# A change to a kernel

A Trainium2 kernel in raw Bass. Each change is traced through the code before it is run; then its result is given, and at the end why.

## The inputs

From the reference program:

~~~python
D_MODEL = 1024
BATCH = 1
SEQ = 512
DEPTH = 1
DEC_BATCH = 1
DEC_SEQ = 32
PAST_LEN = 512
CHUNK = 64
Q_BLOCK = 128
EPS = 1e-6
NEG = -1e30
H_A = 8
DK_A = 64
DV_A = 2 * DK_A
H_B = 8
DK_B = 64
DV_B = 64
N_BUCKETS = 32
MAX_DIST = 128
N_BRANCH = 2
N_KEYS = 128
N_EXPERTS = N_KEYS * N_KEYS
PEER_HEADS = 8
PEER_TOPK = 16
D_QUERY = 256
PEER_BLOCK = 256
QA_W = H_A * 2 * DK_A
KA_W = H_A * 2 * DK_A
VA_W = H_A * DV_A
QB_W = H_B * DK_B
KB_W = H_B * DK_B
VB_W = H_B * DV_B
F_W = H_B
G_W = N_BRANCH * D_MODEL
PROJ_WIDTH = QA_W + KA_W + VA_W + QB_W + KB_W + VB_W + F_W + G_W
kernel_name = "diff_fox_peer_streaming_encoder_step"
_drawn_inputs = setup_inputs
def setup_inputs(seed: int = 0) -> dict:
    key = jax.random.key(seed)
    ks = jax.random.split(key, 26)
    f32 = jnp.float32
    def nrm(k, shape, scale):
        return jax.random.normal(k, shape, f32) * scale
    return {
        "x_prompt": nrm(ks[0], (BATCH, SEQ, D_MODEL), 1.0),
        "x_sample": nrm(ks[1], (DEC_BATCH, DEC_SEQ, D_MODEL), 1.0),
        "cache_a_k": nrm(ks[2], (DEPTH, DEC_BATCH, PAST_LEN, H_A, 2, DK_A), 1.0),
        "cache_a_v": nrm(ks[3], (DEPTH, DEC_BATCH, PAST_LEN, H_A, DV_A), 1.0),
        "cache_b_k": nrm(ks[4], (DEPTH, DEC_BATCH, PAST_LEN, H_B, DK_B), 1.0),
        "cache_b_v": nrm(ks[5], (DEPTH, DEC_BATCH, PAST_LEN, H_B, DV_B), 1.0),
        "cache_b_logf": jax.nn.log_sigmoid(3.0 + nrm(ks[6], (DEPTH, DEC_BATCH, PAST_LEN, H_B), 0.5)),
        "rel_bias": nrm(ks[7], (N_BUCKETS, H_A), 0.5),
        "w_in": nrm(ks[8], (DEPTH, D_MODEL, PROJ_WIDTH), D_MODEL ** -0.5),
        "b_f": 3.0 + nrm(ks[9], (DEPTH, H_B), 0.5),
        "lam_q1": nrm(ks[10], (DEPTH, DK_A), 0.1),
        "lam_k1": nrm(ks[11], (DEPTH, DK_A), 0.1),
        "lam_q2": nrm(ks[12], (DEPTH, DK_A), 0.1),
        "lam_k2": nrm(ks[13], (DEPTH, DK_A), 0.1),
        "subln_g": 1.0 + nrm(ks[14], (DEPTH, DV_A), 0.05),
        "w_pa": nrm(ks[15], (DEPTH, VA_W, D_MODEL), VA_W ** -0.5),
        "w_pb": nrm(ks[16], (DEPTH, VB_W, D_MODEL), VB_W ** -0.5),
        "w_o": nrm(ks[17], (DEPTH, D_MODEL, D_MODEL), D_MODEL ** -0.5),
        "norm1_g": 1.0 + nrm(ks[18], (DEPTH, D_MODEL), 0.05),
        "norm2_g": 1.0 + nrm(ks[19], (DEPTH, D_MODEL), 0.05),
        "peer_wq": nrm(ks[20], (DEPTH, D_MODEL, PEER_HEADS * D_QUERY), D_MODEL ** -0.5),
        "peer_subkeys": nrm(ks[21], (DEPTH, PEER_HEADS, 2, N_KEYS, D_QUERY // 2), (D_QUERY // 2) ** -0.5),
        "peer_u": nrm(ks[22], (DEPTH, N_EXPERTS, D_MODEL), D_MODEL ** -0.5),
        "peer_v": nrm(ks[23], (DEPTH, N_EXPERTS, D_MODEL), PEER_HEADS ** -0.5),
        "final_g": 1.0 + nrm(ks[24], (D_MODEL,), 0.05),
    }
def setup_inputs(seed=0):
    import zlib
    import numpy as np
    out = dict(_drawn_inputs(seed))
    spreads = {}
    factors = {'cache_b_logf': 4.621, 'lam_q1': 6.36}
    for name, (base, spread) in spreads.items():
        noise = np.random.default_rng([zlib.crc32(name.encode()), seed]).standard_normal(out[name].shape)
        drawn = base * np.exp(spread * noise) if base else spread * noise
        out[name] = __import__('jax').numpy.asarray(drawn.astype(out[name].dtype))
    for name, factor in factors.items():
        out[name] = (out[name] * factor).astype(out[name].dtype)
    return out
~~~

## The kernel

This version passes the check below. Parts that the changes do not touch are left out, as marked.

~~~python
import math
from contextlib import ExitStack
import concourse.bass as bass
import numpy as np
from concourse import mybir
F32 = mybir.dt.float32
I32 = mybir.dt.int32
U32 = mybir.dt.uint32
ALU = mybir.AluOpType
ACT = mybir.ActivationFunctionType
AX = mybir.AxisListType
P = 128
D = 1024
KT = D // P
SEQ = 512
DEC = 32
PAST = 512
NTOK = SEQ + DEC
TILES = 5
HEADS = 8
DKA = 64
DVA = 128
DVB = 64
N_BUCKETS = 32
# ... lines 25 to 29 left out
TOPK = 16
SLOTS = HEADS * TOPK
N_KEYS = 128
PC = 16
CW = 256
WBUFS = 3
RING = 6
BLOCK = 4
DIAGS = 3
STAGES = 3
QK_SCALE = DKA ** -0.5
REL = 384
QA, KA, VA, QB, KB, VB, FL, GL = 0, 1024, 2048, 3072, 3584, 4096, 4608, 4616
PROJ = [("f", FL, 0)]
PROJ += [("qa", QA + c, c // P) for c in range(0, 1024, CW)]
# ... lines 45 to 55 stand in the diff
    return P * (t + 1) if t < TILES - 1 else NTOK
STEPS = [[v] for v in range(8)] + [[v, v + 1] for v in range(8, 16, 2)]
ATTEND, NORM_O, TURN_O = 1, 1 + len(STEPS) + 2, 2 + len(STEPS) + 2
YPROJ = TURN_O + 1
OPROJ = YPROJ + 4
NORM_X = OPROJ + 2
TURN_X = NORM_X + 1
QPROJ = TURN_X + 1
# ... lines 64 to 76 stand in the diff
        return [("pa", CW * (p - YPROJ)), ("pb", CW * (p - YPROJ))]
    if OPROJ <= p < NORM_X:
        return [("o", CW * (2 * (p - OPROJ) + j)) for j in range(2)]
    if QPROJ <= p < SCORE:
        return [("wq", CW * (2 * (p - QPROJ) + j)) for j in range(2)]
# ... lines 82 to 124 stand in the diff
    count, out = [0] * WBUFS, []
    for n, (kind, _) in enumerate(WEIGHTS):
        count[n % WBUFS] += 32 if kind == "f" else 16
# ... lines 128 to 134 left out
def bucket_table():
    half, exact = N_BUCKETS // 2, N_BUCKETS // 4
# ... lines 137 to 152 left out
def build(nc, d):
    with ExitStack() as ctx:
        def sb(name, shape, dt=F32):
            return ctx.enter_context(nc.sbuf_tensor(name, shape, dt))
        def sem(name):
            return ctx.enter_context(nc.semaphore(name))
        def psum(name, n):
# ... lines 160 to 166 stand in the diff
        va = sb("va", [P, TILES, HEADS * DVA])
        vb = sb("vb", [P, TILES, HEADS * DVB])
        wbuf = sb("wbuf", [P, WBUFS, KT, CW])
        bias = sb("bias", [P, HEADS, 2 * P])
        x2 = sb("x2", [P, D])
# ... lines 172 to 174 left out
        ident = sb("ident", [P, P])
# ... lines 176 to 178 left out
        colg1 = sb("colg1", [P, KT])
        colsub = sb("colsub", [P, 1])
        lams = sb("lams", [P, 8])
# ... lines 182 to 188 stand in the diff
        lfs = sb("lfs", [16, DEC])
        foxq = x2[0:16, :].rearrange("p (h q) -> p h q", h=HEADS)
        idx = sb("idx", [P, 2, SLOTS], I32)
# ... lines 192 to 200 left out
        sst = sb("sst", [P, 16])
        sstat = sb("sstat", [P, 16])
        newton = sb("newton", [P, 8])
        F = sb("F", [P, 6272])
# ... lines 205 to 210 left out
        gates = F[:, 3072:5120].rearrange("p (k q) -> p k q", k=16)
# ... lines 212 to 224 left out
        pos2 = F[:, 6016:6144].bitcast(U32)
        pa_u = F[:, 2048:2176].bitcast(U32)
# ... lines 227 to 238 stand in the diff
        rbb = ring_all[0:N_BUCKETS, 0:1024].rearrange("p (h q) -> p h q", h=HEADS)
        rb = ring_all[0:N_BUCKETS, 1024:1032]
# ... lines 241 to 249 stand in the diff
        w_landed = [sem(f"w_landed{i}") for i in range(WBUFS)]
        w_used = sem("w_used")
        x_landed = [sem(f"x_landed{t}") for t in range(TILES)]
        small_landed = sem("small_landed")
        hot_landed = sem("hot_landed")
        zeroed = sem("zeroed")
# ... lines 256 to 262 stand in the diff
        x_normed = sem("x_normed")
        h_turned = sem("h_turned")
        h_stored = sem("h_stored")
# ... lines 266 to 268 left out
        skew_saved = [sem("skew_saved0"), sem("skew_saved1")]
        bias_landed = sem("bias_landed")
# ... lines 271 to 277 stand in the diff
        clogf_landed = sem("clogf_landed")
        lam_exp = sem("lam_exp")
# ... lines 280 to 282 left out
        scored = sem("scored")
# ... lines 284 to 294 left out
        gates_landed = sem("gates_landed")
# ... lines 296 to 309 left out
        route_ready = sem("route_ready")
# ... lines 311 to 323 left out
        summed = sem("summed")
        y_saved = sem("y_saved")
# ... lines 326 to 339 stand in the diff
            return slice(P * t, P * t + rows_of(t))
# ... lines 341 to 347 stand in the diff
        def _(sp):
            sp.dma_start(hot, d["hot"]).then_inc(hot_landed, 16)
            sp.dma_start(rb, d["rel_bias"]).then_inc(hot_landed, 16)
            with nc.allow_non_contiguous_dma(reason="short rows"):
                for r in range(2):
                    sp.dma_start(bfcol[8 * r:8 * r + 8, :], d["b_f"].rearrange("o h -> h o")).then_inc(small_landed, 16)
                sp.dma_start(colg1[:, :], d["norm1_g"][0].rearrange("(k p) -> p k", p=P)).then_inc(small_landed, 16)
                sp.dma_start(colsub[:, :], d["subln_g"].rearrange("o p -> p o")).then_inc(small_landed, 16)
            sp.dma_start(decay[:, :], d["decay"]).then_inc(small_landed, 16)
            for n, name in enumerate(("lam_q1", "lam_k1", "lam_q2", "lam_k2")):
                sp.dma_start(lamw[:, n * DKA:(n + 1) * DKA], d[name].broadcast_to([P, DKA])).then_inc(small_landed, 16)
            sp.dma_start(g2row[:, :], d["norm2_g"].broadcast_to([P, D])).then_inc(small_landed, 16)
            sp.dma_start(gfrow[:, :], d["final_g"].rearrange("(o n) -> o n", o=1).broadcast_to([P, D])).then_inc(small_landed, 16)
            matrices = {"pa": d["w_pa"], "pb": d["w_pb"], "o": d["w_o"], "wq": d["peer_wq"]}
            for n, (kind, col) in enumerate(WEIGHTS):
                if n >= WBUFS:
                    sp.wait_ge(w_used, n - WBUFS + 1)
                wb, landed = wbuf[:, n % WBUFS], w_landed[n % WBUFS]
# ... lines 366 to 377 left out
        def _(pool):
# ... lines 379 to 393 left out
            def gather(k, a, slot, waits):
                for who, value in waits:
                    pool.wait_ge(who, value)
                if waits:
                    pool.sem_inc(slot_free, 1)
# ... lines 399 to 402 left out
            def experts(t, b):
                s0 = SLOTS * t + BLOCK * b
                q = s0 // BLOCK
# ... lines 406 to 411 stand in the diff
                    pool.wait_ge(dotted, s0 - BLOCK * (STAGES - 1))
                nc.gpsimd.tensor_copy(stage[:, a, :], idx[:, t % 2, BLOCK * b:BLOCK * b + BLOCK]).then_inc(staged[a], 1)
# ... lines 414 to 447 left out
        def _(act):
            steps = [0]
            def step(ins):
                steps[0] += 1
                ins.then_inc(act_step, 1)
                act.wait_ge(act_step, steps[0])
            norms = [0]
            sums = [0]
            def rms_sum(junk, src, n, col):
                sums[0] += 1
                nc.scalar.activation(junk, src, ACT.Square, accum_out=sst[0:n, col:col + 1]).then_inc(ssq_sum, 1)
            def rms_root_(n, a, b):
# ... lines 460 to 466 stand in the diff
                    act.wait_ge(skew_saved[h % 2], 16 * (h // 2))
                nc.scalar.activation(toep[:, h % 2, :], (pt, po)[h % 2][:, 0:REL],
                                     ACT.Copy).then_inc(toep_copied, 1)
# ... lines 470 to 474 left out
            nc.scalar.activation(lams[:, 2:4], lams[:, 0:2], ACT.Exp).then_inc(lam_exp, 1)
            for s in skew_saved:
                act.wait_ge(s, 16 * (HEADS // 2))
# ... lines 478 to 548 stand in the diff
                act.dma_start(d["o_va"][0:SEQ, :].rearrange("(k p) n -> p k n", p=P), va[:, 0:4, :]).then_inc(kv_saved, 16)
                act.dma_start(d["o_va"][SEQ:NTOK, :], va[0:DEC, 4, :]).then_inc(kv_saved, 16)
                act.dma_start(d["o_vb"][0:SEQ, :].rearrange("(k p) n -> p k n", p=P), vb[:, 0:4, :]).then_inc(kv_saved, 16)
                act.dma_start(d["o_vb"][SEQ:NTOK, :], vb[0:DEC, 4, :]).then_inc(kv_saved, 16)
            def load_cache():
                act.wait_ge(pv_done, 16 * (TILES - 1))
                act.wait_ge(route_ready, TILES - 1)
                act.wait_ge(kv_saved, 16 * 6)
                for r in range(2):
                    act.dma_start(flog[8 * r:8 * r + 8, 0:PAST], d["clfT"]).then_inc(clogf_landed, 16)
                act.dma_start(kaT[:, :, 0:PAST], d["ckaT"].rearrange("(k p) n -> p k n", p=P)).then_inc(cache_landed, 16)
                act.dma_start(kbT[:, :, 0:PAST], d["ckbT"].rearrange("(k p) n -> p k n", p=P)).then_inc(cache_landed, 16)
                act.dma_start(va[:, 0:4, :], d["cva"].rearrange("(k p) n -> p k n", p=P)).then_inc(cache_landed, 16)
                act.dma_start(vb[:, 0:4, :], d["cvb"].rearrange("(k p) n -> p k n", p=P)).then_inc(cache_landed, 16)
            def attend(t, s):
                nq, nk = rows_of(t), keys_of(t)
                for u in STEPS[s - 1] if 1 <= s <= len(STEPS) else ():
# ... lines 566 to 569 left out
                    if nk % P:
                        nc.scalar.activation(aT[0:nk % P, u % 2, full * nq:full * nq + nq],
                                             pt[0:nk % P, full * nq:full * nq + nq], ACT.Copy
# ... lines 573 to 582 stand in the diff
                        if n >= 4:
                            m = n - 4
                            act.wait_ge(turned, 16 * t + (m // 2 if m < 16 else m - 8) + 1)
                        nc.scalar.activation(prob[0:nq, n % 4, 0:nk], score_bank(t, n)[0:nq, 0:nk], ACT.Exp,
                                             bias=nmax[0:nq, n:n + 1], accum_out=rsum[0:nq, n:n + 1]
                                             ).then_inc(exped, 1)
            def turn_o(t, j):
                nq = rows_of(t)
                bank = po if j == 1 else pt
                act.wait_ge(o_turned, 3 * t + j + 1)
                src = bank[:, 0:4 * nq].rearrange("p (k q) -> p k q", k=4)
                if j == 0:
                    nc.scalar.activation(obT[:, :, 0:nq], src, ACT.Copy).then_inc(oT_stored, 1)
                else:
                    nc.scalar.activation(oaT[:, 4 * j - 4:4 * j, 0:nq], src, ACT.Copy,
# ... lines 598 to 605 stand in the diff
                    rms_root_(nq, 0, 8)
# ... lines 607 to 613 stand in the diff
                elif p == NORM_X:
                    act.wait_ge(x2_stored, 4 * t + 4)
# ... lines 616 to 619 left out
                elif p == TURN_X:
                    for half, bank in enumerate((pt, po)):
                        act.wait_ge(xb_turned, 2 * t + half + 1)
# ... lines 623 to 650 left out
            def experts(t, b):
# ... lines 652 to 661 left out
            def finish(t):
                nq = rows_of(t)
                act.wait_ge(summed, t + 1)
                act.wait_ge(dotted, SLOTS * t + slots_of(t))
                rms_sum(xb[0:nq, t % 2, :], acc[0:nq, :], nq, 8)
                rms_root_(nq, 8, 9)
# ... lines 668 to 674 stand in the diff
                elif what == "experts_loop":
# ... lines 676 to 682 stand in the diff
            act.wait_ge(y_saved, 16 * TILES)
        @block.tensor
        def _(pe):
            item = [0]
            def next_w():
                n = item[0]
                pe.wait_ge(w_landed[n % WBUFS], LANDED[n])
                item[0] += 1
                return wbuf[:, n % WBUFS]
            pe.wait_ge(consts, 7)
            pe.wait_ge(rb_spread, 1)
            for h in range(HEADS):
                if h >= 2:
                    pe.wait_ge(toep_copied, h - 1)
                nc.tensor.matmul((pt if h % 2 == 0 else po)[:, 0:REL], rbb[:, h, :], hot, start=True, stop=True
# ... lines 698 to 754 stand in the diff
                    if n < 16:
                        h, m = n // 2, n % 2
                        half = slice(64 * m, 64 * m + 64)
                        q, kk = qaT[half, h, cols], kaT[half, h, :]
                    else:
                        h = n - 16
                        half = slice(64 * (h % 2), 64 * (h % 2) + 64)
# ... lines 762 to 936 left out
            def experts(t, b):
# ... lines 938 to 945 left out
            def experts_loop(t):
                experts(t, 0)
                blocks = slots_of(t) // BLOCK
                with pe.Fori(0, (blocks - 2) // STAGES) as i:
                    for m in range(STAGES):
                        for k in range(BLOCK - 1):
                            s = SLOTS * t + BLOCK * (m + 1) + k
# ... lines 953 to 959 stand in the diff
                elif what == "experts_loop":
                    experts_loop(t)
        @block.vector
        def _(dve):
            steps = [0]
            def step(ins):
                steps[0] += 1
                ins.then_inc(dve_step, 1)
                dve.wait_ge(dve_step, steps[0])
            norms = [0]
            sums = [0]
            def rms_mean(n, a, b, width, from_act=True):
                if from_act:
                    sums[0] += 1
                    dve.wait_ge(ssq_sum, sums[0])
                nc.vector.tensor_scalar(sst[0:n, a:b], sst[0:n, a:b], 1.0 / width, EPS, ALU.mult, ALU.add
                                        ).then_inc(ssq_mean, 1)
            def rms_invert(n, a, b):
                norms[0] += 1
                dve.wait_ge(rms_root, norms[0])
                r, t = sstat[0:n, a:b], newton[0:n, 0:b - a]
                step(nc.vector.reciprocal(r, r))
                step(nc.vector.tensor_tensor(t, r, r, ALU.mult))
# ... lines 983 to 990 stand in the diff
            dve.wait_ge(small_landed, 16 * 11)
            for j in range(2):
                a = lamw[:, 2 * j * DKA:(2 * j + 1) * DKA]
                nc.vector.tensor_tensor_reduce(out=a, in0=a, in1=lamw[:, (2 * j + 1) * DKA:(2 * j + 2) * DKA],
                                               scale=1.0, scalar=0.0, op0=ALU.mult, op1=ALU.add,
# ... lines 996 to 999 left out
            neglam = lams[:, 5:6]
# ... lines 1001 to 1037 stand in the diff
                    step(nc.vector.memset(ones16, 1.0))
# ... lines 1039 to 1048 stand in the diff
                nq, nk = rows_of(t), keys_of(t)
                if s == 0:
# ... lines 1051 to 1254 left out
            def finish(t):
                nq = rows_of(t)
                rms_mean(nq, 8, 9, D)
                rms_invert(nq, 8, 9)
# ... lines 1259 to 1265 stand in the diff
                elif what == "experts_loop":
                    experts_loop(t)
                elif what == "finish":
                    finish(t)
_OUTS = [("o_y", (NTOK, D)), ("o_kaT", (1024, NTOK)), ("o_kbT", (512, NTOK)), ("o_va", (NTOK, 1024)),
# ... lines 1271 to 1292 left out
    y, kaT, kbT, va, vb, lfT = (r[name] for name, _ in _OUTS)
# ... lines 1294 to 1301 left out
~~~

## The check

Each version is built for the chip and then run in the instruction-level simulator with its race detector on. The run must end, and the outputs must be finite and agree with the reference within bounds. A version can fail by a data race, a semaphore race, a deadlock, NaN or inf, wrong values, a read of memory that it has not written, or a refusal by the build. The simulator fills memory that was never written with NaN and refuses most reads of bytes that still belong to an earlier tile.

## Change 1, to the kernel above

~~~diff
--- before.py
+++ after.py
@@ -45,11 +45,13 @@
 PROJ += [("ka", KA + c, c // P) for c in range(0, 1024, CW)]
 PROJ += [("qb", QB + c, c // P) for c in range(0, 512, CW)]
 PROJ += [("kb", KB + c, c // P) for c in range(0, 512, CW)]
-PROJ += [("g", GL + c, c // P) for c in range(0, 2048, CW)]
 PROJ += [("va", VA + c, c) for c in range(0, 1024, CW)]
 PROJ += [("vb", VB + c, c) for c in range(0, 512, CW)]
-GROUPS = [(0,), (1, 2), (3, 4)]
+PROJ += [("g", GL + c, c // P) for c in range(0, 2048, CW)]
 CHUNKS = len(PROJ)
+GROUPS = [(0,), (1, 2, 3, 4)]
+ZSTAGES = 4
+FINISHED = 3
 def rows_of(t):
     return P if t < TILES - 1 else DEC
 def keys_of(t):
@@ -64,13 +66,12 @@
 SCORE = QPROJ + 4
 TOP = SCORE + 1
 PIECES = TOP + 11
-LOAD_X, NORM_H, TURN_H, CHUNK0 = 0, 1, 2, 3
 def score_tasks(v):
     return (2 * v, 2 * v + 1) if v < 8 else (v + 8,)
 def weight_items(event):
     what, i, p = event
     if what == "project":
-        return [PROJ[p - CHUNK0][:2]] if p >= CHUNK0 else []
+        return [PROJ[p][:2]]
     if what != "front":
         return []
     if YPROJ <= p < OPROJ:
@@ -82,43 +83,65 @@
     return [("sk", 0)] if p == SCORE else []
 def weight_of(event):
     what, i, p = event
-    if what == "project":
-        return 4.0 if p < CHUNK0 else 0.7 + 0.026 * cols_of_group(i)
     if p == 0:
-        return 12.0 if i == TILES - 1 else 0.1
+        return 12.0 if i == TILES - 1 else 4.0
     if ATTEND <= p < NORM_O:
         return 3.0 + 0.8 * min(i, 3)
     return {NORM_O: 4.0, TURN_O: 4.0, NORM_X: 3.0, TURN_X: 3.0, PIECES - 1: 2.0}.get(p, 6.5)
+def wait_of(p):
+    if ATTEND <= p < NORM_O or p >= TOP:
+        return 5.0
+    return 3.0 if p in (NORM_O, TURN_O, NORM_X, TURN_X) else 0.5
+def spread(todo, cost, turns):
+    total, done, n, out = sum(map(cost, todo)), 0.0, 0, []
+    for b in range(turns):
+        part = []
+        while n < len(todo) and (b == turns - 1 or done < total * (b + 1) / turns):
+            part.append(todo[n])
+            done += cost(todo[n])
+            n += 1
+        out.append(part)
+    return out
 def make_plan():
-    def ahead(t):
-        g = [i for i, group in enumerate(GROUPS) if group[0] == t]
-        return ([("project", g[0], p) for p in range(CHUNK0 + CHUNKS)] if g else []) + \
-            [("front", t, p) for p in range(PIECES)]
-    plan = ahead(0)
+    plan = [("load_x", 0, 0), ("load_x", 1, 0), ("norm_h", 0, 0), ("turn_h", 0, 0)]
+    norms = [(what, t, 0) for t in range(1, TILES) for what in ("norm_h", "turn_h", "load_x") if t + 1 < TILES or what != "load_x"]
+    chunks = [("project", 0, i) for i in range(CHUNKS)]
+    for n, part in enumerate(spread(chunks, lambda e: 1.0, len(norms))):
+        plan += part + [norms[n]]
+    fronts = [("front", 0, p) for p in range(PIECES)]
+    total, done, n = sum(wait_of(p) for p in range(PIECES)), 0.0, 0
+    for event in fronts:
+        plan.append(event)
+        done += wait_of(event[2])
+        while n < CHUNKS and (event is fronts[-1] or n < CHUNKS * done / total):
+            plan.append(("project", 1, n))
+            n += 1
     for t in range(TILES - 1):
-        todo = ahead(t + 1)
-        total, done, n = sum(map(weight_of, todo)), 0.0, 0
+        parts = spread([("front", t + 1, p) for p in range(PIECES)], weight_of, SLOTS // BLOCK - FINISHED)
         for b in range(SLOTS // BLOCK):
             plan.append(("experts", t, b))
-            while n < len(todo) and (b == SLOTS // BLOCK - 1 or done < total * (b + 1) / (SLOTS // BLOCK)):
-                plan.append(todo[n])
-                done += weight_of(todo[n])
-                n += 1
+            plan += parts[b] if b < len(parts) else []
         if t == TILES - 2:
             plan.append(("pack", t + 1, 0))
         plan.append(("finish", t, 0))
     return plan + [("experts_loop", TILES - 1, 0), ("finish", TILES - 1, 0)]
 def cols_of_group(g):
     return sum(rows_of(t) for t in GROUPS[g])
-def proj_tasks(kind, g):
-    return len(GROUPS[g]) if kind in ("va", "vb") else 1
-Z_BEFORE = {}
-_n = 0
+def units_of(g, i):
+    kind = PROJ[i][0]
+    if kind == "f":
+        return [(0,)]
+    if kind in ("va", "vb"):
+        return [GROUPS[g][j:j + 2] for j in range(0, len(GROUPS[g]), 2)]
+    return [(0, 1)] if 2 * cols_of_group(g) <= 512 else [(0,), (1,)]
+UNITS, SAVES = {}, {}
+_n = _m = 0
 for _g in range(len(GROUPS)):
-    for _i, (_kind, _, _) in enumerate(PROJ):
-        Z_BEFORE[_g, _i] = _n
-        _n += proj_tasks(_kind, _g)
-    Z_BEFORE[_g, CHUNKS] = _n
+    for _i in range(CHUNKS):
+        UNITS[_g, _i], SAVES[_g, _i] = _n, _m
+        _n += len(units_of(_g, _i))
+        _m += len(units_of(_g, _i)) if PROJ[_i][0] in ("qa", "qb", "g") else 0
+    UNITS[_g, CHUNKS], SAVES[_g, CHUNKS] = _n, _m
 PLAN = make_plan()
 WEIGHTS = [item for event in PLAN for item in weight_items(event)]
 def landed_counts():
@@ -160,7 +183,7 @@
             return ctx.enter_context(nc.psum_tensor(name, [P, n], F32))
         ring_all = sb("ring", [P, RING * 2 * D])
         ring = ring_all[:, :].rearrange("p (r n) -> p r n", r=RING)
-        qT = sb("qT", [P, 12, 2 * P])
+        qT = sb("qT", [P, 12, P])
         qaT, qbT = qT[:, 0:8, :], qT[:, 8:12, :]
         kaT = sb("kaT", [P, 8, NTOK])
         kbT = sb("kbT", [P, 4, NTOK])
@@ -182,7 +205,7 @@
         decay = sb("decay", [16, 12])
         bfcol = sb("bfcol", [16, 1])
         ckey = sb("ckey", [16, NTOK])
-        cqry = sb("cqry", [16, 2 * P])
+        cqry = sb("cqry", [16, NTOK])
         carry = sb("carry", [16, 1])
         vsum = sb("vsum", [P, D])
         coefd = sb("coefd", [P, 1])
@@ -227,12 +250,6 @@
         pb_u = F[:, 2176:2304].bitcast(U32)
         pab = F[:, 2304:2560].rearrange("p (b s) -> p b s", b=2)
         e12 = F[:, 2560:2816].rearrange("p (b s) -> p b s", b=2)
-        hT = F[:, 0:2048].rearrange("p (k n) -> p k n", k=KT)
-        hT_flat = F[:, 0:2048]
-        xin = F[:, 2048:4096].rearrange("p (t n) -> p t n", t=2)
-        gstage = F[:, 4096:5120].rearrange("p (b n) -> p b n", b=2)
-        fx = F[0:16, 2048:2304]
-        fe = F[0:16, 2304:2560]
         flog = F[0:16, 2560:2560 + NTOK]
         ones16 = F[0:16, 3136:3136 + NTOK]
         cscan = F[0:16, 3712:3712 + NTOK]
@@ -241,9 +258,20 @@
         hot = ring_all[0:N_BUCKETS, 1056:1056 + REL]
         toep = ring_all[:, 1536:2304].rearrange("p (b n) -> p b n", b=2)
         lamw = ring_all[:, 2304:2304 + 4 * DKA]
+        most = max(cols_of_group(g) for g in range(len(GROUPS)))
+        fx, fe, flog_g, ones_g, cscan_g = (ring_all[0:16, i * most:(i + 1) * most] for i in range(5))
+        h0 = 2560
+        hT = []
+        for g in range(len(GROUPS)):
+            n = cols_of_group(g)
+            hT.append(ring_all[:, h0:h0 + KT * n].rearrange("p (k n) -> p k n", k=KT))
+            h0 += KT * n
+        xin = ring_all[:, h0:h0 + 2 * D].rearrange("p (b n) -> p b n", b=2)
+        zstage = ring_all[:, h0 + 2 * D:h0 + 2 * D + ZSTAGES * most].rearrange("p (b n) -> p b n", b=ZSTAGES)
         ps_all = psum("ps", 1024)
         ps = [ps_all[:, 0:512], ps_all[:, 512:1024]]
-        pz = [psum("pz0", 512), psum("pz1", 512)]
+        pz_all = psum("pz", 1024)
+        pz = [pz_all[:, 0:512], pz_all[:, 512:1024]]
         pt = psum("pt", 512)
         po = psum("po", 512)
         acc = psum("acc", 1024)
@@ -256,7 +284,6 @@
         consts = sem("consts")
         dve_step = sem("dve_step")
         act_step = sem("act_step")
-        sst_cleared = sem("sst_cleared")
         ssq_sum = sem("ssq_sum")
         ssq_mean = sem("ssq_mean")
         rms_root = sem("rms_root")
@@ -271,7 +298,8 @@
         bias_ready = sem("bias_ready")
         z_mm = sem("z_mm")
         z_stored = sem("z_stored")
-        gate_saved = [sem("gate_saved0"), sem("gate_saved1")]
+        z_saved = [sem(f"z_saved{b}") for b in range(ZSTAGES)]
+        q_landed = sem("q_landed")
         flog_parts = sem("flog_parts")
         flog_ready = sem("flog_ready")
         decay_ready = sem("decay_ready")
@@ -326,14 +354,15 @@
         kv_saved = sem("kv_saved")
         logf_saved = sem("logf_saved")
         skew = nc.dram_tensor("skew", (HEADS, P * (REL + 1)), F32, kind="Internal").ap()
-        gT = nc.dram_tensor("gT", (2 * D, NTOK), F32, kind="Internal").ap()
-        gT_t = gT.rearrange("(k p) n -> p k n", p=P)
+        zT = nc.dram_tensor("zT", (1536 + 2 * D, NTOK), F32, kind="Internal").ap()
+        zT_t = zT.rearrange("(k p) n -> p k n", p=P)
+        z_first = {"qa": 0, "qb": 8, "g": 12}
         block = ctx.enter_context(nc.Block())
         def group_of(t):
             return next(g for g, group in enumerate(GROUPS) if t in group)
         def group_cols(g):
             return slice(P * GROUPS[g][0], P * GROUPS[g][0] + cols_of_group(g))
-        def q_cols(t):
+        def h_cols(t):
             c0 = P * (t - GROUPS[group_of(t)][0])
             return slice(c0, c0 + rows_of(t))
         def tile_cols(t):
@@ -341,7 +370,14 @@
         def x_rows(t):
             return d["x_prompt"][0, P * t:P * t + P, :] if t < 4 else d["x_sample"][0, :, :]
         def score_bank(t, n):
-            return ps[n % 2] if t < TILES - 1 else ps_all
+            if t == TILES - 1:
+                return (ps_all, pz_all)[n % 2]
+            return (ps + pz)[n % score_banks(t)]
+        def score_banks(t):
+            return 4 if 0 < t < TILES - 1 else 2
+        def wait_saved(engine, g):
+            for b in range(ZSTAGES):
+                engine.wait_ge(z_saved[b], 16 * ((SAVES[g, CHUNKS] + ZSTAGES - 1 - b) // ZSTAGES))
         def slots_of(t):
             return SLOTS if t < 4 else SLOTS // 4
         @block.sync
@@ -406,6 +442,10 @@
                 a = q % STAGES
                 if b == 0:
                     pool.wait_ge(route_ready, t + 1)
+                    if t == 0:
+                        pool.wait_ge(z_mm, UNITS[len(GROUPS) - 1, CHUNKS])
+                        pool.wait_ge(logf_saved, 16 * len(GROUPS))
+                        wait_saved(pool, len(GROUPS) - 1)
                     if t == TILES - 1:
                         pool.wait_ge(packed, 16 * 9)
                 if q >= STAGES:
@@ -460,7 +500,6 @@
                 norms[0] += 1
                 act.wait_ge(ssq_mean, norms[0])
                 nc.scalar.activation(sstat[0:n, a:b], sst[0:n, a:b], ACT.Sqrt).then_inc(rms_root, 1)
-            act.wait_ge(sst_cleared, 1)
             for h in range(HEADS):
                 act.wait_ge(toep_mm, h + 1)
                 if h >= 2:
@@ -478,71 +517,71 @@
             for h in range(HEADS):
                 act.dma_start(bias[:, h, :], skew[h, 0:P * REL].rearrange("(p l) -> p l", l=REL)
                               [:, P - 1:P - 1 + 2 * P]).then_inc(bias_landed, 16)
-            gate_n = [0]
-            def project(g, p):
+            def load_x(t, _):
+                if t >= 2:
+                    act.wait_ge(h_turned, 2 * (t - 2) + 2)
+                act.dma_start(xin[0:rows_of(t), t % 2, :], x_rows(t)).then_inc(x_landed[t], 16)
+            def norm_h(t, _):
+                r = rows_of(t)
+                act.wait_ge(x_landed[t], 16)
+                if t:
+                    act.wait_ge(ssq_sum, sums[0])
+                rms_sum(x2[0:r, :], xin[0:r, t % 2, :], r, t)
+                rms_root_(r, t, t + 1)
+            def turn_h(t, _):
+                r = rows_of(t)
+                for half, bank in enumerate((pt, po)):
+                    act.wait_ge(h_turned, 2 * t + half + 1)
+                    for k in range(4):
+                        f = 4 * half + k
+                        nc.scalar.activation(hT[group_of(t)][:, f, h_cols(t)], bank[:, k * r:(k + 1) * r],
+                                             ACT.Copy, scale=colg1[:, f:f + 1]).then_inc(h_stored, 1)
+            def project(g, i):
                 n = cols_of_group(g)
-                tiles = GROUPS[g]
-                if p == LOAD_X:
-                    if g:
-                        act.wait_ge(route_ready, tiles[0])
-                        act.wait_ge(logf_saved, 16 * g)
-                    for j, t in enumerate(tiles):
-                        act.dma_start(xin[0:rows_of(t), j, :], x_rows(t)).then_inc(x_landed[t], 16)
-                elif p == NORM_H:
-                    for j, t in enumerate(tiles):
-                        act.wait_ge(x_landed[t], 16)
-                        r = rows_of(t)
-                        if j:
-                            act.wait_ge(ssq_sum, sums[0])
-                        rms_sum(hT_flat[0:r, 0:D], xin[0:r, j, :], r, 0 + j)
-                    rms_root_(P, 0, len(tiles))
-                elif p == TURN_H:
-                    for j, t in enumerate(tiles):
-                        r = rows_of(t)
-                        for half in range(2):
-                            act.wait_ge(h_turned, 2 * t + half + 1)
-                            for k in range(4):
-                                f = 4 * half + k
-                                nc.scalar.activation(hT[:, f, q_cols(t)], pz[half][:, k * r:(k + 1) * r],
-                                                     ACT.Copy, scale=colg1[:, f:f + 1]).then_inc(h_stored, 1)
-                else:
-                    chunk(g, p - CHUNK0, n)
-            def chunk(g, i, n):
                 kind, col, f0 = PROJ[i]
-                bank = pz[i % 2]
-                if kind == "g" and gate_n[0] >= 2:
-                    act.wait_ge(gate_saved[gate_n[0] % 2], 16 * (gate_n[0] // 2))
-                act.wait_ge(z_mm, CHUNKS * g + i + 1)
-                pair = bank[:, 0:2 * n].rearrange("p (j n) -> p j n", j=2)
-                if kind == "f":
-                    step(nc.scalar.activation(fx[:, 0:n], bank[0:16, 0:n], ACT.Identity, bias=bfcol[:, 0:1]))
-                    step(nc.scalar.activation(fe[:, 0:n], fx[:, 0:n], ACT.Abs))
-                    step(nc.scalar.activation(fe[:, 0:n], fe[:, 0:n], ACT.Exp, scale=-1.0))
-                    nc.scalar.activation(fe[:, 0:n], fe[:, 0:n], ACT.Ln, bias=1.0).then_inc(z_stored, 1)
-                elif kind in ("va", "vb"):
-                    dst = va if kind == "va" else vb
-                    for j, t in enumerate(GROUPS[g]):
-                        r = rows_of(t)
-                        nc.scalar.activation(dst[0:r, t, f0:f0 + CW], bank[0:r, j * CW:(j + 1) * CW], ACT.Copy
-                                             ).then_inc(z_stored, 1)
-                elif kind == "g":
-                    b = gate_n[0] % 2
-                    dst = gstage[:, b, 0:2 * n].rearrange("p (j n) -> p j n", j=2)
-                    nc.scalar.activation(dst, pair, ACT.Sigmoid).then_inc(z_stored, 1)
-                    act.wait_ge(z_stored, Z_BEFORE[g, i + 1])
-                    act.dma_start(gT_t[:, f0:f0 + 2, group_cols(g)], dst).then_inc(gate_saved[b], 16)
-                    gate_n[0] += 1
-                else:
-                    dst = {"qa": qaT, "ka": kaT, "qb": qbT, "kb": kbT}[kind]
-                    cc = slice(0, n) if kind[0] == "q" else group_cols(g)
-                    nc.scalar.activation(dst[:, f0:f0 + 2, cc], pair, ACT.Copy,
-                                         scale=QK_SCALE if kind[0] == "q" else 1.0).then_inc(z_stored, 1)
-                if i == CHUNKS - 1:
+                for m, unit in enumerate(units_of(g, i)):
+                    z = UNITS[g, i] + m
+                    bank = pz[z % 2]
+                    act.wait_ge(z_mm, z + 1)
+                    if kind == "f":
+                        if g:
+                            act.wait_ge(flog_ready, g)
+                        step(nc.scalar.activation(fx[:, 0:n], bank[0:16, 0:n], ACT.Identity, bias=bfcol[:, 0:1]))
+                        step(nc.scalar.activation(fe[:, 0:n], fx[:, 0:n], ACT.Abs))
+                        step(nc.scalar.activation(fe[:, 0:n], fe[:, 0:n], ACT.Exp, scale=-1.0))
+                        last = nc.scalar.activation(fe[:, 0:n], fe[:, 0:n], ACT.Ln, bias=1.0)
+                    elif kind in ("va", "vb"):
+                        dst = va if kind == "va" else vb
+                        for j, t in enumerate(unit):
+                            r = rows_of(t)
+                            last = nc.scalar.activation(dst[0:r, t, f0:f0 + CW], bank[0:r, j * CW:(j + 1) * CW],
+                                                        ACT.Copy)
+                    else:
+                        pair = bank[:, 0:len(unit) * n].rearrange("p (j n) -> p j n", j=len(unit))
+                        f = slice(f0 + unit[0], f0 + unit[0] + len(unit))
+                        if kind in ("ka", "kb"):
+                            dst = {"ka": kaT, "kb": kbT}[kind][:, f, group_cols(g)]
+                            last = nc.scalar.activation(dst, pair, ACT.Copy)
+                        else:
+                            b, turn = (SAVES[g, i] + m) % ZSTAGES, (SAVES[g, i] + m) // ZSTAGES
+                            if turn:
+                                act.wait_ge(z_saved[b], 16 * turn)
+                            dst = zstage[:, b, 0:len(unit) * n].rearrange("p (j n) -> p j n", j=len(unit))
+                            if kind == "g":
+                                last = nc.scalar.activation(dst, pair, ACT.Sigmoid)
+                            else:
+                                last = nc.scalar.activation(dst, pair, ACT.Copy, scale=QK_SCALE)
+                    last.then_inc(z_stored, 1)
+                    if kind in z_first:
+                        act.wait_ge(z_stored, z + 1)
+                        k0 = z_first[kind] + f.start
+                        act.dma_start(zT_t[:, k0:k0 + len(unit), group_cols(g)], dst).then_inc(z_saved[b], 16)
+                if i == 3:
                     act.wait_ge(flog_ready, g + 1)
-                    act.dma_start(d["o_lfT"][:, group_cols(g)], flog[0:8, 0:n]).then_inc(logf_saved, 16)
-                    act.wait_ge(z_stored, Z_BEFORE[g, CHUNKS])
-                    if g == len(GROUPS) - 1:
-                        save_kv()
+                    act.dma_start(d["o_lfT"][:, group_cols(g)], flog_g[0:8, 0:n]).then_inc(logf_saved, 16)
+                if i == CHUNKS - 1 and g == len(GROUPS) - 1:
+                    act.wait_ge(z_stored, UNITS[g, CHUNKS])
+                    save_kv()
             def save_kv():
                 act.dma_start(d["o_kaT"].rearrange("(k p) n -> p k n", p=P), kaT[:, :, :]).then_inc(kv_saved, 16)
                 act.dma_start(d["o_kbT"].rearrange("(k p) n -> p k n", p=P), kbT[:, :, :]).then_inc(kv_saved, 16)
@@ -573,10 +612,6 @@
                                              ).then_inc(tail_stored, 1)
                     nc.scalar.activation(aT[:, u % 2, 0:full * nq], pt[:, 0:full * nq], ACT.Copy
                                          ).then_inc(turn_stored, 1)
-                if s == 0 and t in [group[0] for group in GROUPS]:
-                    for b in range(2):
-                        act.wait_ge(gate_saved[b], 16 * (gate_n[0] // 2))
-                    act.wait_ge(logf_saved, 16 * (group_of(t) + 1))
                 for v in STEPS[s] if s < len(STEPS) else ():
                     for n in score_tasks(v):
                         act.wait_ge(maxed, 24 * t + n + 1)
@@ -598,8 +633,13 @@
                                          scale=colsub[:, 0:1]).then_inc(oT_stored, 1)
             def front(t, p):
                 nq = rows_of(t)
-                if p == 0 and t == TILES - 1:
-                    load_cache()
+                if p == 0:
+                    if t:
+                        act.wait_ge(scored, 24 * t)
+                    wait_saved(act, group_of(t))
+                    act.dma_start(qT[:, :, 0:nq], zT_t[:, 0:12, tile_cols(t)]).then_inc(q_landed, 16)
+                    if t == TILES - 1:
+                        load_cache()
                 elif ATTEND <= p < NORM_O:
                     attend(t, p - ATTEND)
                 elif p == NORM_O:
@@ -607,7 +647,7 @@
                     turn_o(t, 0)
                 elif p == TURN_O:
                     act.wait_ge(oa_normed, t + 1)
-                    act.dma_start(gates[:, :, 0:nq], gT_t[:, :, tile_cols(t)]).then_inc(gates_landed, 16)
+                    act.dma_start(gates[:, :, 0:nq], zT_t[:, 12:28, tile_cols(t)]).then_inc(gates_landed, 16)
                     act.dma_start(xres[0:nq, :], x_rows(t)).then_inc(xres_landed, 16)
                     turn_o(t, 1)
                     turn_o(t, 2)
@@ -668,7 +708,7 @@
                 act.wait_ge(y_ready, t + 1)
                 out = d["o_y"][P * t:P * t + nq, :]
                 act.dma_start(out, xb[0:nq, t % 2, :]).then_inc(y_saved, 16)
-            act_stages = {"project": project, "front": front, "experts": experts}
+            act_stages = {"load_x": load_x, "norm_h": norm_h, "turn_h": turn_h, "project": project, "front": front, "experts": experts}
             for what, t, p in PLAN:
                 if what in act_stages:
                     act_stages[what](t, p)
@@ -676,7 +716,7 @@
                     experts_loop(t)
                 elif what == "pack":
                     pack_sample()
-                else:
+                elif what == "finish":
                     finish(t)
             act.wait_ge(kv_saved, 16 * 6)
             act.wait_ge(logf_saved, 16 * len(GROUPS))
@@ -698,57 +738,55 @@
                                  ).then_inc(toep_mm, 1)
             pe.wait_ge(toep_copied, HEADS)
             pe.wait_ge(bias_ready, 1)
-            def project(g, p):
+            def turn_h(t, _):
+                r = rows_of(t)
+                pe.wait_ge(x_normed, t + 1)
+                if t:
+                    pe.wait_ge(h_stored, 8 * t)
+                for half, bank in enumerate((pt, po)):
+                    for k in range(4):
+                        f = 4 * half + k
+                        last = nc.tensor.transpose(bank[:, k * r:(k + 1) * r], xin[0:r, t % 2, f * P:(f + 1) * P],
+                                                   ident[0:r, 0:r])
+                    last.then_inc(h_turned, 1)
+            def project(g, i):
                 n = cols_of_group(g)
-                if p == TURN_H:
-                    for j, t in enumerate(GROUPS[g]):
-                        r = rows_of(t)
-                        pe.wait_ge(x_normed, t + 1)
-                        if t:
-                            pe.wait_ge(h_stored, 8 * t)
-                            pe.wait_ge(z_stored, Z_BEFORE[g, 0])
-                        for half in range(2):
-                            for k in range(4):
-                                f = 4 * half + k
-                                last = nc.tensor.transpose(pz[half][:, k * r:(k + 1) * r],
-                                                           xin[0:r, j, f * P:(f + 1) * P], ident[0:r, 0:r])
-                            last.then_inc(h_turned, 1)
-                elif p >= CHUNK0:
-                    i = p - CHUNK0
-                    kind, col, f0 = PROJ[i]
-                    wb = next_w()
-                    if i == 0:
-                        pe.wait_ge(h_stored, 8 * (GROUPS[g][-1] + 1))
-                    if i >= 2:
-                        pe.wait_ge(z_stored, Z_BEFORE[g, i - 1])
-                    bank = pz[i % 2]
-                    if kind in ("va", "vb"):
-                        for j, t in enumerate(GROUPS[g]):
-                            for k in range(KT):
-                                last = nc.tensor.matmul(bank[0:rows_of(t), j * CW:(j + 1) * CW], hT[:, k, q_cols(t)],
-                                                        wb[:, k, :], start=(k == 0), stop=(k == KT - 1))
-                    else:
-                        m = 16 if kind == "f" else P
-                        for j in range(1 if kind == "f" else 2):
-                            for k in range(KT):
-                                last = nc.tensor.matmul(bank[0:m, j * n:(j + 1) * n], wb[:, k, j * P:j * P + m],
-                                                        hT[:, k, 0:n], start=(k == 0), stop=(k == KT - 1))
+                kind, col, f0 = PROJ[i]
+                wb = next_w()
+                if i == 0:
+                    pe.wait_ge(h_stored, 8 * (GROUPS[g][-1] + 1))
+                for m, unit in enumerate(units_of(g, i)):
+                    z = UNITS[g, i] + m
+                    bank = pz[z % 2]
+                    if z >= 2:
+                        pe.wait_ge(z_stored, z - 1)
+                    for j, x in enumerate(unit):
+                        for k in range(KT):
+                            if kind in ("va", "vb"):
+                                r = rows_of(x)
+                                out, left, right = bank[0:r, j * CW:(j + 1) * CW], hT[g][:, k, h_cols(x)], wb[:, k, :]
+                            else:
+                                w = 16 if kind == "f" else P
+                                out, left, right = bank[0:w, j * n:(j + 1) * n], wb[:, k, x * P:x * P + w], hT[g][:, k, :]
+                            last = nc.tensor.matmul(out, left, right, start=(k == 0), stop=(k == KT - 1))
                     last.then_inc(z_mm, 1)
-                    pe.wait_ge(z_mm, CHUNKS * g + i + 1)
-                    pe.sem_inc(w_used, 1)
+                pe.wait_ge(z_mm, UNITS[g, i + 1] if i + 1 < CHUNKS else UNITS[g, CHUNKS])
+                pe.sem_inc(w_used, 1)
             def attend(t, step_):
                 nq, nk = rows_of(t), keys_of(t)
-                cols = q_cols(t)
+                cols = slice(0, nq)
                 bank = min(nk, 512)
                 if step_ == 0:
                     if t:
                         pe.wait_ge(sc_stored, 4 * t)
-                    pe.wait_ge(z_stored, Z_BEFORE[group_of(t), CHUNKS])
+                    pe.wait_ge(z_stored, UNITS[group_of(t), CHUNKS])
+                    pe.wait_ge(h_stored, 8 * TILES)
+                    pe.wait_ge(q_landed, 16 * (t + 1))
                     if t == TILES - 1:
                         pe.wait_ge(cache_landed, 64)
                     pe.wait_ge(foxq_ready, t + 1)
                 def scores(n):
-                    back = 2 if t < TILES - 1 else 1
+                    back = score_banks(t)
                     if n >= back:
                         pe.wait_ge(exped, 24 * t + n - back + 1)
                     s = score_bank(t, n)
@@ -953,7 +991,7 @@
                             n = freed(s)[1]
                             add_v(t, s % RING, (n - 1) % DIAGS, i * (STAGES * (BLOCK - 1)) + n)
                 experts(t, blocks - 1)
-            pe_stages = {"project": project, "front": front, "experts": experts}
+            pe_stages = {"turn_h": turn_h, "project": project, "front": front, "experts": experts}
             for what, t, p in PLAN:
                 if what in pe_stages:
                     pe_stages[what](t, p)
@@ -983,8 +1021,6 @@
                 step(nc.vector.tensor_tensor(t, t, sst[0:n, a:b], ALU.mult))
                 step(nc.vector.tensor_scalar(t, t, -0.5, 1.5, ALU.mult, ALU.add))
                 step(nc.vector.tensor_tensor(r, r, t, ALU.mult))
-            nc.vector.memset(sst[:, :], 1.0).then_inc(sst_cleared, 1)
-            dve.wait_ge(sst_cleared, 1)
             dve.wait_ge(hot_landed, 32)
             nc.vector.tensor_copy(rbb, rb.rearrange("p (h o) -> p h o", o=1).broadcast_to([N_BUCKETS, HEADS, P])
                                   ).then_inc(rb_spread, 1)
@@ -1001,37 +1037,36 @@
             step(nc.vector.tensor_scalar(colsub[:, :], colsub[:, :], 1.0 - LAMBDA_INIT, None, ALU.mult))
             dve.wait_ge(bias_landed, 16 * HEADS)
             nc.vector.memset(bias[0:CHUNK, :, 2 * P - CHUNK:2 * P], NEG).then_inc(bias_ready, 1)
-            def decay_operands(n, src, k0, nq, q0):
+            def decay_operands(n, src, k0, nq, q0, c0):
                 step(nc.vector.tensor_scalar(ckey[:, k0:k0 + n], src, decay[:, 0:1], decay[:, 1:2],
                                              ALU.mult, ALU.add))
-                step(nc.vector.tensor_scalar(cqry[:, 0:nq], src[:, q0:q0 + nq], decay[:, 2:3], decay[:, 3:4],
+                step(nc.vector.tensor_scalar(cqry[:, c0:c0 + nq], src[:, q0:q0 + nq], decay[:, 2:3], decay[:, 3:4],
                                              ALU.mult, ALU.add))
-            def project(g, p):
-                n = cols_of_group(g)
-                tiles = GROUPS[g]
-                if p == NORM_H:
-                    sums[0] += len(tiles)
-                    dve.wait_ge(ssq_sum, sums[0])
-                    rms_mean(P, 0, len(tiles), D, from_act=False)
-                elif p == TURN_H:
-                    rms_invert(P, 0, len(tiles))
-                    for j, t in enumerate(tiles):
-                        r = rows_of(t)
-                        nc.vector.tensor_scalar(xin[0:r, j, :], xin[0:r, j, :], sstat[0:r, j:j + 1], None, ALU.mult
-                                                ).then_inc(x_normed, 1)
-                elif p == CHUNK0 + 1:
-                    prompt = min(n, SEQ - P * tiles[0])
-                    step(nc.vector.memset(ones16[:, 0:n], 1.0))
-                    dve.wait_ge(z_stored, Z_BEFORE[g, 1])
+            def norm_h(t, _):
+                rms_mean(rows_of(t), t, t + 1, D)
+            def turn_h(t, _):
+                r = rows_of(t)
+                rms_invert(r, t, t + 1)
+                nc.vector.tensor_scalar(xin[0:r, t % 2, :], xin[0:r, t % 2, :], sstat[0:r, t:t + 1], None, ALU.mult
+                                        ).then_inc(x_normed, 1)
+            def project(g, i):
+                if i == 1:
+                    n = cols_of_group(g)
+                    c0 = P * GROUPS[g][0]
+                    prompt = min(n, SEQ - c0)
+                    if g:
+                        dve.wait_ge(logf_saved, 16 * g)
+                    step(nc.vector.memset(ones_g[:, 0:n], 1.0))
+                    dve.wait_ge(z_stored, UNITS[g, 1])
                     step(nc.vector.tensor_scalar(fx[:, 0:n], fx[:, 0:n], 0.0, None, ALU.min))
-                    nc.vector.tensor_tensor(flog[:, 0:n], fx[:, 0:n], fe[:, 0:n], ALU.subtract).then_inc(flog_ready, 1)
+                    nc.vector.tensor_tensor(flog_g[:, 0:n], fx[:, 0:n], fe[:, 0:n], ALU.subtract).then_inc(flog_ready, 1)
                     dve.wait_ge(flog_ready, g + 1)
                     if prompt < n:
-                        step(nc.vector.tensor_copy(lfs[:, :], flog[:, prompt:n]))
-                    step(nc.vector.tensor_tensor_scan(cscan[:, 0:prompt], ones16[:, 0:prompt], flog[:, 0:prompt],
+                        step(nc.vector.tensor_copy(lfs[:, :], flog_g[:, prompt:n]))
+                    step(nc.vector.tensor_tensor_scan(cscan_g[:, 0:prompt], ones_g[:, 0:prompt], flog_g[:, 0:prompt],
                                                       carry[:, 0:1] if g else 0.0, ALU.mult, ALU.add))
-                    step(nc.vector.tensor_copy(carry[:, :], cscan[:, prompt - 1:prompt]))
-                    decay_operands(prompt, cscan[:, 0:prompt], P * tiles[0], prompt, 0)
+                    step(nc.vector.tensor_copy(carry[:, :], cscan_g[:, prompt - 1:prompt]))
+                    decay_operands(prompt, cscan_g[:, 0:prompt], c0, prompt, 0, c0)
             def open_attention(t):
                 nq = rows_of(t)
                 if t == TILES - 1:
@@ -1039,10 +1074,10 @@
                     dve.wait_ge(clogf_landed, 32)
                     step(nc.vector.tensor_copy(flog[:, PAST:NTOK], lfs[:, :]))
                     step(nc.vector.tensor_tensor_scan(cscan, ones16, flog, 0.0, ALU.mult, ALU.add))
-                    decay_operands(NTOK, cscan, 0, DEC, PAST)
+                    decay_operands(NTOK, cscan, 0, DEC, PAST, PAST)
                 if t:
                     dve.wait_ge(seeded, t)
-                cq = cqry[:, q_cols(t) if t < TILES - 1 else slice(0, DEC)].rearrange("p (o q) -> p o q", o=1).broadcast_to([16, HEADS, nq])
+                cq = cqry[:, tile_cols(t)].rearrange("p (o q) -> p o q", o=1).broadcast_to([16, HEADS, nq])
                 pick = decay[:, 4:12].rearrange("p (h o) -> p h o", o=1).broadcast_to([16, HEADS, nq])
                 nc.vector.tensor_tensor(foxq[:, :, 0:nq], cq, pick, ALU.mult).then_inc(foxq_ready, 1)
             def attend(t, s):
@@ -1259,7 +1294,7 @@
                 dve.wait_ge(summed, t + 1)
                 nc.vector.scalar_tensor_tensor(xb[0:nq, t % 2, :], acc[0:nq, :], sstat[0:nq, 8:9], gfrow[0:nq, :],
                                                ALU.mult, ALU.mult).then_inc(y_ready, 1)
-            dve_stages = {"project": project, "front": front, "experts": experts}
+            dve_stages = {"norm_h": norm_h, "turn_h": turn_h, "project": project, "front": front, "experts": experts}
             for what, t, p in PLAN:
                 if what in dve_stages:
                     dve_stages[what](t, p)
~~~

### Trace

1. The hunks, in order.
- PROJ moves "g" after "va" and "vb". GROUPS becomes `[(0,), (1, 2, 3, 4)]`. ZSTAGES and FINISHED are added and CHUNK0 is removed.
- The plan is rebuilt: `load_x`, `norm_h` and `turn_h` become separate events, `spread` is new, and UNITS and SAVES replace Z_BEFORE.
- qT shrinks to [P, 12, P] and cqry grows to [16, NTOK].
- hT, xin, fx, fe, flog_g, ones_g, cscan_g and zstage move into `ring_all`. `pz_all` joins the two pz banks.
- `sst_cleared` and its memset go. `gate_saved` becomes z_saved[4] and q_landed is new. DRAM zT replaces gT.
- Pool gains waits for `z_mm`, `logf_saved` and the four `z_saved` before the first gather. Act, PE and DVE get new stage functions, and Act loads qT from zT.
- Scores rotate over four banks for tiles 1 to 3. cqry is indexed by tile.

2. Ring layout. `cols_of_group` gives 128 for group 0 and 3*128+32 = 416 for group 1, so `most` = 416. Five scan strips end at 2080, under h0 = 2560. hT[0] takes 2560 to 3584, hT[1] takes 3584 to 6912, xin takes 6912 to 8960, and zstage takes 8960 to 10624. The ring holds 6*2*1024 = 12288 floats, so everything fits and the new regions are disjoint. PSUM is ps 2, pz 2, pt 1, po 1 and acc 2, which makes 8 banks, as many as the Trainium skill's PSUM page gives. SBUF shrinks: qT gives back 6144 bytes per partition and cqry takes 1152.

3. Do the strips collide with the start-up users of the ring? rbb, rb, hot and toep lie in 0:2304. DVE's project code stands after `dve.wait_ge(bias_landed, 16 * HEADS)`. The bias DMAs come after Act's waits on `skew_saved`, and those after the Toeplitz matmuls and copies. So rbb, hot and toep are finished with before `ones_g` is set. lamw, at 2304:2560, is untouched. Closed.

4. The start of the plan. `plan = [("load_x", 0, 0), ("load_x", 1, 0), ("norm_h", 0, 0), ("turn_h", 0, 0)]`. Tiles 0 and 1 are loaded into xin slots 0 and 1. On Act, norm_h(0) waits `x_landed[0]` at 16, squares into x2 and increments `ssq_sum`. DVE's `rms_mean` waits for it, Act takes the root, and DVE inverts and scales xin. PE waits `x_normed` at 1, then transposes into pt and po. Act copies to hT[0] after `h_turned` 1 and 2. The rows written to sst and sstat are the rows read (r of them), so removing the memset leaves no unset row here. Closed.

5. The list of remaining norms. The line is `norms = [(what, t, 0) for t in range(1, TILES) for what in ("norm_h", "turn_h", "load_x") if t + 1 < TILES or what != "load_x"]`. Expanded by hand:
- t = 1: norm_h 1, turn_h 1, load_x 1
- t = 2: norm_h 2, turn_h 2, load_x 2
- t = 3: norm_h 3, turn_h 3, load_x 3
- t = 4: norm_h 4, turn_h 4

That is 11 events. The filter tests `t + 1 < TILES`, yet the emitted tuple carries `t`. Is tile 2 loaded before its norm? The only earlier load_x events are 0, 1 and 1 again; load_x 2 stands after turn_h 2. Tile 4 gets no load at all.

6. Can another engine or event supply `x_landed[2]`? In `load_x`, Act issues `act.dma_start(xin[0:rows_of(t), t % 2, :], x_rows(t)).then_inc(x_landed[t], 16)`. The same engine's `norm_h` has `act.wait_ge(x_landed[t], 16)`. The dispatch `for what, t, p in PLAN` calls `act_stages[what](t, p)` in plan order. `load_x` is only in Act's table, and the old increments in `project`, under LOAD_X, are removed. With t = 2, Act therefore waits for an increment whose DMA stands later in Act's own stream.

7. Does Act get as far as norm_h 2? CHUNKS is 1+4+4+2+2+4+2+8 = 27. `spread` over 11 turns gives bounds 2.45, 4.91, 7.36 and 9.82. So chunks 0 to 2 come before norm_h 1, chunks 3 and 4 before turn_h 1, chunks 5 to 7 before the second load_x 1, and chunks 8 and 9 before norm_h 2. These must be tested for an earlier fault.

8. Chunk 0 is "f", unit 0. PE waits `h_stored` at 8, which turn_h 0 provides, and fills pz[0]. Act waits `z_mm` at 1 and writes fx and fe through `step`, and the last activation raises `z_stored` to 1. Chunk 1 has unit (0, 1), since 2*128 is at most 512, in pz[1]. On DVE, i == 1 sets ones_g, waits `z_stored` at 1, and makes flog_g, cscan_g, carry and the decay operands, ordered by `step` or `flog_ready`. At chunk 3 Act waits `flog_ready` at 1 before saving flog_g. DVE meets i == 1 before norm_h 1 and needs nothing later from Act. No cycle here.

9. Bank reuse in chunks 0 to 9. For group 0, UNITS[0, i] = i for these chunks. At z = 2 PE waits `z_stored` at 1, and at z = 9 it waits for 8, so the earlier user of that pz bank has been read. zstage for qa, chunks 1 to 4, uses slots 0 to 3 with turn = 0, so no slot is reused before chunk 9 (qb). Chunks 5 to 8 are ka and go straight to kaT. Chunk 9 has SAVES = 4, slot 0 and turn 1, so Act waits z_saved[0] at 16, which chunk 1's DMA supplies. Each save DMA follows `act.wait_ge(z_stored, z + 1)`. Closed.

10. The repeated load_x 1: is it a race? It rewrites xin slot 1. Before it, Act's turn_h 1 waits `h_turned` at 3 and 4, so the transposes that read slot 1 have ended, and DVE's scaling came before those through `x_normed`. `x_landed[1]` goes from 16 to 32, while its only printed wait, for 16, has already passed. Nothing between this load and norm_h 2 reads slot 1. It is wasteful but ordered.

11. So Act reaches norm_h 2 and stops at `x_landed[2]` = 0. PE can finish chunk 9 but then stops in turn_h 2 at `x_normed` 3, because DVE stops in `rms_mean` at the third `ssq_sum`. Pool needs `route_ready`, which comes after the front on the same engines. No engine can release Act.

12. The later places are not reached. The qT load is guarded by `wait_saved` and `scored`. The pz banks used for scores in tile 1 onward follow the last projection, which the plan flushes by `event is fronts[-1]`. No earlier failure comes from them.

13. Weighing. The missing index shift in `norms` leaves Act waiting for a DMA that it would itself issue later. This holds on every schedule, and steps 3 and 7 to 10 show no earlier race. The tile-4 load that is never emitted is a second fault of the same line, met only later. The forecast is a hang at norm_h of tile 2.

Verdict before the run: it deadlocks (chance of passing: 2 in 100).

### Result

The version deadlocked.

~~~text
DeadlockException: Deadlock detected!
simulate(): machine quiescent with 52 timeline(s) still parked — deadlock:
  core 0 I-12283: parked on SemWait { wait: SyncWait { sync_type: semaphore, id: 115, ant_name: Some("ssq_sum"), wait_mode: sem_ge_imm, wait_value: Some(3), wait_reg: None }, receive_overhead_ns: 7 }
  core 0 I-414: parked on SemWait { wait: SyncWait { sync_type: semaphore, id: 170, ant_name: Some("route_ready"), wait_mode: sem_ge_imm, wait_value: Some(1), wait_reg: None }, receive_overhead_ns: 8 }
  core 0 I-4206: parked on SemWait { wait: SyncWait { sync_type: semaphore, id: 106, ant_name: Some("x_landed2"), wait_mode: sem_ge_imm, wait_value: Some(16), wait_reg: None }, receive_overhead_ns: 4 }
[cut]
~~~

## Trying a fix

Steps 5 to 7 found this fault. Act's wait is `x_landed2` at 16; DVE's is `ssq_sum` at 3, the third norm; Pool's is `route_ready` at 1. The rest of the message is cut. The repair must make `norms` emit load_x for tile t + 1.

~~~diff
--- before.py
+++ after.py
@@ -105,5 +105,5 @@
 def make_plan():
     plan = [("load_x", 0, 0), ("load_x", 1, 0), ("norm_h", 0, 0), ("turn_h", 0, 0)]
-    norms = [(what, t, 0) for t in range(1, TILES) for what in ("norm_h", "turn_h", "load_x") if t + 1 < TILES or what != "load_x"]
+    norms = [(what, t + 1 if what == "load_x" else t, 0) for t in range(1, TILES) for what in ("norm_h", "turn_h", "load_x") if t + 1 < TILES or what != "load_x"]
     chunks = [("project", 0, i) for i in range(CHUNKS)]
     for n, part in enumerate(spread(chunks, lambda e: 1.0, len(norms))):
~~~

The list now loads tiles 2, 3 and 4, each before its norm, and every tile once. `load_x` waits for `h_turned` at 2, 4 and 6, which covers the transposes that last read the reused xin slot. The list still has 11 events, so the spread is unchanged. The remaining risk is a fault the hang hid, in the group 1 projections, the four score banks or the ring handover to Pool; the printed waits there appear sufficient. Chance of passing: 88 in 100.

The patched version passed the check.

The run confirms that the hang is gone and that the check passes in the simulator; the patched version was not run on a chip. The patch cures the fault by index alone and adds no wait. Nothing of the change is undone. Load t + 1 stays behind turn_h t, although `h_turned` would let it be issued ahead of it.

## Why change 1 failed

An engine does not go past an unmet wait in its stream, so a wait must not stand ahead of the only increment that can satisfy it in that same stream. The rule comes from the code: Act both issues the loads and waits for them. Before the change, LOAD_X came ahead of NORM_H in each group and loaded every tile of the group. A chip would hang too; the Trainium skill's page on debugging hangs names unsatisfiable semaphore waits as a cause.

The trace in hindsight. Steps 5 to 7 decided it, and the cause is the real one. Step 11 is false where it says that PE "then stops in turn_h 2 at `x_normed` 3". With 27 chunks over 11 turns the fifth bound is 12.27, so chunks 10, 11 and 12 stand before turn_h 2. Act has stored chunks 0 to 9, so `z_stored` is 10; PE runs chunks 10 and 11 and parks at z = 12, waiting for `z_stored` at 11. The verdict does not depend on this. The second fault, the missing tile-4 load, is absent in the patched version, whose pass settles that the later places meet the check in the simulator.

To carry over. When loads, norms and transposes are split into plan events, expand the event list by hand and check that every tile is loaded, that a load issued by the engine that waits for it stands ahead of that wait in its stream, and that the guard and the emitted index agree.
